# A change to a kernel

A Trainium2 kernel in Tile. Each change is traced through the code before it is run; then its result is given, and at the end why.

## The inputs

From the reference program:

~~~python
D_MODEL = 1024
BATCH = 1
SEQ = 256
DEPTH = 1
GRID_W = 64
CTX_LEN = 256
HEAD_DIM = 64
ATTN_HEADS = 8
ATTN_KV_HEADS = 2
GQA_GROUP = ATTN_HEADS // ATTN_KV_HEADS
RET_HEADS = 8
ATTN_WIDTH = ATTN_HEADS * HEAD_DIM
KV_WIDTH = ATTN_KV_HEADS * HEAD_DIM
RET_WIDTH = RET_HEADS * HEAD_DIM
MIX_WIDTH = ATTN_WIDTH + RET_WIDTH
IN_PROJ_WIDTH = ATTN_WIDTH + 2 * KV_WIDTH + 4 * RET_WIDTH
SPLITS = (ATTN_WIDTH, ATTN_WIDTH + KV_WIDTH, ATTN_WIDTH + 2 * KV_WIDTH,
          ATTN_WIDTH + 2 * KV_WIDTH + RET_WIDTH, ATTN_WIDTH + 2 * KV_WIDTH + 2 * RET_WIDTH,
          ATTN_WIDTH + 2 * KV_WIDTH + 3 * RET_WIDTH)
FFN_HIDDEN = -(-8 * D_MODEL // (3 * 256)) * 256
N_MOD = 6
QBLOCK = 128
RET_CHUNK = 128
ROPE_BASE = 10000.0
ATTN_SCALE = HEAD_DIM ** -0.5
EPS = 1e-6
D_MIX = D_MODEL
HGRN_W = D_MIX // 2
CONV_W = D_MIX - HGRN_W
HGRN_HEADS = 4
HGRN_DV = HGRN_W // HGRN_HEADS
HGRN_DK = 128
HGRN_F = HGRN_HEADS * HGRN_DK
CONV_GROUPS = 8
CONV_K = 3
CHUNK = 64
def setup_inputs(seed=0):
    out = dict(first_inputs(seed))
    for name, value in second_inputs(seed + 1).items():
        if name != "x":
            out[name + "_2"] = value
    return out
def setup_inputs(seed=0):
    import zlib
    import numpy as np
    out = dict(_drawn_inputs(seed))
    spreads = {}
    factors = {'g_post_mix': 2.733,
     'g_post_ffn': 2.841,
     'q_norm_g': 8.0,
     'k_norm_g': 8.0,
     'ffn1_norm_2': 5.902,
     'mix_norm_2': 2.919,
     'lb_param_2': 8.0,
     'hgrn_out_norm_2': 8.0,
     'xattn_norm_2': 8.0,
     'mem_norm_2': 8.0,
     'ffn2_norm_2': 24.046,
     'final_norm_2': 8.085}
    for name, (base, spread) in spreads.items():
        noise = np.random.default_rng([zlib.crc32(name.encode()), seed]).standard_normal(out[name].shape)
        drawn = base * np.exp(spread * noise) if base else spread * noise
        out[name] = __import__('jax').numpy.asarray(drawn.astype(out[name].dtype))
    for name, factor in factors.items():
        out[name] = (out[name] * factor).astype(out[name].dtype)
    return out
~~~

## The kernel

This version passes the check below. Parts that the changes do not touch are left out, as marked.

~~~python
from contextlib import ExitStack
import numpy as np
import concourse.bass as bass
import concourse.tile as tile
from concourse import mybir
from concourse._compat import with_exitstack
F32 = mybir.dt.float32
F32R = mybir.dt.float32r
U32 = mybir.dt.uint32
I32 = mybir.dt.int32
ACTF = mybir.ActivationFunctionType
ALU = mybir.AluOpType
AXX = mybir.AxisListType.X
P = 128
D = 1024
KT = D // P
FF = 2816
NCH = FF // 256
EPS = 1e-6
RING = 8
RAWS = 4
LOOK = 6
AHEAD = 3
PACE = 1.1
COLS = {}
_n = 0
for _name, _w in (("b_mod", 48), ("g_pre_mix", 8), ("g_pre_ffn", 8), ("ffn1_norm_2", 8), ("mix_norm_2", 8),
                  ("xattn_norm_2", 8), ("mem_norm_2", 8), ("ffn2_norm_2", 8), ("c", 8), ("c_ctx", 8),
                  ("lb_param_2", 8), ("conv_w_2", 12)):
    COLS[_name] = _n
    _n += _w
NCOL = _n
ROWS = {}
# ... lines 34 to 39 left out
NROW = _n
K_ID = 0
K_COS = 128
K_SIN = K_COS + 128
K_POS = K_SIN + 128
NKEEP = K_POS + 8
NDIFF = 4 * P
NMASK = 7 * 128
NCONST = NKEEP + NDIFF + NMASK
# ... lines 49 to 74 left out
class Costed:
    def __init__(self, pe):
        self.pe = pe
        self.spent = 0.0
    def matmul(self, out, lhsT, rhs, start, stop):
        n = 1
        for d in rhs.shape[1:]:
            n *= d
        self.spent += n / 2400.0 * (1 if rhs.dtype == F32R else 4) + 0.003
        self.pe.matmul(out=out, lhsT=lhsT, rhs=rhs, start=start, stop=stop)
    def transpose(self, out, in_, ident):
        self.spent += 0.11
        self.pe.transpose(out, in_, ident)
@with_exitstack
def blocks_kernel(ctx: ExitStack, tc: tile.TileContext, a, out):
    nc = tc.nc
    act = nc.scalar.activation
    dve = nc.vector
    pool = nc.gpsimd
    pe = Costed(nc.tensor)
    const = ctx.enter_context(tc.tile_pool(name="const", bufs=1))
    wp = ctx.enter_context(tc.tile_pool(name="wp", bufs=1))
    sp = ctx.enter_context(tc.tile_pool(name="sp", bufs=1))
    ps = ctx.enter_context(tc.tile_pool(name="ps", bufs=1, space=bass.MemoryType.PSUM))
    serial = [0]
    def nm(base):
        serial[0] += 1
        return f"{base}{serial[0]}"
    def k4(shape=(P, D), dt=F32):
        return sp.tile(list(shape), dt, tag="k4", bufs=7, name=nm("k4_"))
    def kr(shape=(P, D), dt=F32):
        return sp.tile(list(shape), dt, tag="row", bufs=2, name=nm("row_"))
    def km(shape=(P, D), dt=F32):
        return sp.tile(list(shape), dt, tag="macc", bufs=2, name=nm("macc_"))
    def k2(shape=(P, 512), dt=F32):
        return sp.tile(list(shape), dt, tag="k2", bufs=12, name=nm("k2_"))
    def k1(shape=(P, 256), dt=F32):
        return sp.tile(list(shape), dt, tag="k1", bufs=4, name=nm("k1_"))
    def kh(shape=(P, 2, P), dt=F32R):
        return sp.tile(list(shape), dt, tag="kh", bufs=6, name=nm("kh_"))
    def sm(n):
        return sp.tile([P, n], F32, tag="sm", bufs=32, name=nm("sm_"), padded_shape=[P, 16])
    def pmm(shape=(P, 512)):
        return ps.tile(list(shape), F32, tag="mm", bufs=2, name=nm("mm_"))
    def ptp(shape=(P, 4, P)):
        return ps.tile(list(shape), F32, tag="tp", bufs=2, name=nm("tp_"))
    def pacc(shape=(P, 512)):
        return ps.tile(list(shape), F32, tag="acc", bufs=4, name=nm("acc_"))
    keep = const.tile([P, NKEEP], F32, name="keep")
    cols = const.tile([P, NCOL], F32, name="cols")
    small = const.tile([P, 144], F32, name="small")
    ident = keep[:, K_ID:K_ID + P]
    x_res = {t: const.tile([P, D], F32, name=f"x_{t}") for t in "AB"}
    ktm = const.tile([P, 8, 256], F32, name="ktm")
    vm = const.tile([P, 2, D], F32, name="vm")
    ones = const.tile([P, P], F32, name="ones")
    def col(name, j):
        o = COLS[name] + j
        return cols[:, o:o + 1]
    def row_src(name):
        o, w = ROWS[name]
        return a["rows"][o:o + w].partition_broadcast(P)
    order = []
    at = {"dma": 0, "use": 0, "cur": -1, "raw": 0, "live": 0, "look": LOOK, "next": 0.0}
    clock = [0.0]
    class Unit:
        def __init__(self, shape, parts, uses, kind="split", cost=0.0):
            self.shape, self.parts, self.uses, self.kind = shape, parts, uses, kind
            self.ok = False
            self.cost = PACE if kind == "split" else 0.0 if kind == "plain" or not parts else cost
            self.index = len(order)
            order.append(self)
        def load(self):
            raw = wp.tile([P, 1024], F32, tag="raw", bufs=RAWS, name=nm("raw_"))
            self.raw = raw.rearrange("p (a b) -> p a b", a=self.shape[0])
            for c0, c1, src in self.parts:
                nc.sync.dma_start(out=self.raw[:, :, c0:c1], in_=src)
        def prepare(self):
            if self.kind == "split":
                hi = wp.tile([P, 1024], F32R, tag="hi", bufs=RING, name=nm("hi_"))
                lo = wp.tile([P, 1024], F32R, tag="lo", bufs=RING, name=nm("lo_"))
                self.hi, self.lo = (z.rearrange("p (a b) -> p a b", a=self.shape[0]) for z in (hi, lo))
                act(out=self.hi, in_=self.raw, func=ACTF.Copy)
                dve.tensor_tensor(out=self.lo, in0=self.raw, in1=self.hi, op=ALU.subtract)
            elif self.kind != "plain":
                self.kind(self)
            self.ok = True
        def get(self):
            assert self.ok
            at["cur"] = max(at["cur"], self.index)
            self.uses -= 1
            if self.uses == 0:
                if self.kind == "split":
                    at["live"] -= 1
                else:
                    at["raw"] -= 1
            return (self.hi, self.lo) if self.kind == "split" else self.raw
    def prefetch():
        while True:
            moved = False
            if at["dma"] < len(order) and (not order[at["dma"]].parts or at["raw"] < RAWS):
                u = order[at["dma"]]
                u.load()
                at["raw"] += bool(u.parts)
                at["dma"] += 1
                moved = True
            if at["use"] < at["dma"] and at["use"] <= at["cur"] + at["look"] and clock[0] >= at["next"]:
                u = order[at["use"]]
                if u.kind != "split" or at["live"] < RING:
                    u.prepare()
                    at["next"] = max(at["next"], clock[0] - 1) + u.cost
                    if u.kind == "split":
                        at["live"] += 1
                    if u.kind != "plain" and u.parts:
                        at["raw"] -= 1
                    if u.kind not in ("plain", "split"):
                        at["cur"] = max(at["cur"], u.index) if at["cur"] == u.index - 1 else at["cur"]
                        skipped.add(u.index)
                    at["use"] += 1
                    moved = True
            while at["cur"] + 1 in skipped:
                at["cur"] += 1
            if not moved:
                return
    skipped = set()
    def w_unit(w, r0, kt, c0, width, uses, kind="split"):
        src = w[r0:r0 + kt * P, c0:c0 + width].rearrange("(k p) c -> p k c", p=P)
        return Unit((kt, width), [(0, width, src)], uses, kind)
    def drive(*gens):
        threads = [[g, 0.0, None, False] for g in gens]
        idle = 0
        while threads:
            prefetch()
            can = [th for th in threads if th[1] <= clock[0] + 1e-6 and (th[2] is None or th[2].ok)]
            strict = [th for th in can if th[2] is None or th[2].index <= at["cur"] or th[3]
                      or at["use"] > min(th[2].index + AHEAD, len(order) - 1)]
            can = strict or can
            if can:
                th = can[0]
            else:
                later = [th[1] for th in threads if th[2] is None or th[2].ok]
                clock[0] = max(clock[0], min(min(later, default=1e9), clock[0] + 0.2))
                idle += 1
                continue
            before = pe.spent
            try:
                delay, need, *urgent = next(th[0])
            except StopIteration:
                threads.remove(th)
                continue
            finally:
                clock[0] += pe.spent - before
            idle = 0 if pe.spent > before else idle + 1
            at["look"] = LOOK + idle // 12
            assert idle < 20000, ("no thread goes on", at, [(th[0].__name__, th[0].gi_frame.f_lineno,
                                  th[2] and (th[2].index, th[2].ok)) for th in threads])
            th[1], th[2], th[3] = clock[0] + delay, need, bool(urgent)
    def until(cond):
        while not cond():
            yield 0.2, None
    def mm3(o, lh, ll, rh, rl, start, stop):
        pe.matmul(out=o, lhsT=lh, rhs=rh, start=start, stop=False)
        pe.matmul(out=o, lhsT=lh, rhs=rl, start=False, stop=False)
        pe.matmul(out=o, lhsT=ll, rhs=rh, start=False, stop=stop)
    def rstd_of(ss, width, n=1):
        v, u, q = sm(n), sm(n), sm(n)
        dve.tensor_scalar(out=v, in0=ss, scalar1=1.0 / width, scalar2=EPS, op0=ALU.mult, op1=ALU.add)
        dve.tensor_scalar(out=u.bitcast(I32), in0=v.bitcast(I32), scalar1=-0.5, scalar2=float(0x5F3759DF),
                          op0=ALU.mult, op1=ALU.add)
        for beta in (3.0, 12.0, 768.0):
            if n == 1:
                dve.scalar_tensor_tensor(out=q, in0=u, scalar=u, in1=v, op0=ALU.mult, op1=ALU.mult)
            else:
                dve.tensor_tensor(out=q, in0=u, in1=u, op=ALU.mult)
                dve.tensor_tensor(out=q, in0=q, in1=v, op=ALU.mult)
            dve.scalar_tensor_tensor(out=u, in0=q, scalar=beta, in1=u, op0=ALU.subtract, op1=ALU.mult)
        dve.tensor_scalar(out=u, in0=u, scalar1=-1.0 / 8192, scalar2=None, op0=ALU.mult)
        return u
    def square_sum(x):
        junk = k4()
        ss = sm(1)
        act(out=junk, in_=x, func=ACTF.Square, accum_out=ss)
        return ss
    def rms(x):
        return rstd_of(square_sum(x), D)
    def t_bank(src, b, m=4):
        t = ptp()
        for j in range(m):
            pe.transpose(t[:, j, :], src[:, (b + j) * P:(b + j + 1) * P], ident)
        return t
    def split_cols(hi, lo, gname, t, b):
        for j in range(4):
            act(out=hi[:, b + j, :], in_=t[:, j, :], func=ACTF.Copy, scale=col(gname, b + j))
        for j in range(4):
            dve.scalar_tensor_tensor(out=lo[:, b + j, :], in0=t[:, j, :], scalar=col(gname, b + j),
                                     in1=hi[:, b + j, :], op0=ALU.mult, op1=ALU.subtract)
    def split_plain(hi, lo, t, b, m=4):
        act(out=hi[:, b:b + m, :], in_=t[:, 0:m, :], func=ACTF.Copy)
        dve.tensor_tensor(out=lo[:, b:b + m, :], in0=t[:, 0:m, :], in1=hi[:, b:b + m, :], op=ALU.subtract)
    def xt_pair():
        return k4((P, 8, P), F32R), k4((P, 8, P), F32R)
    def xj_pair(dt=F32R):
        return tuple(sp.tile([P, 8, 256], dt, tag=f"xj{i}", bufs=1, name=nm(f"xj{i}_")) for i in range(2))
    def bc3(v, n, w):
        return v.unsqueeze(2).to_broadcast([P, n, w])
    def flat(v):
        return v.rearrange("p a b -> p (a b)")
    w_mod, w_in, w_out, wkv = a["w_mod"][0], a["w_in"][0], a["w_out"][0], a["w_kv_mem_2"][0]
    w_in2 = a["w_in_2"][0]
    accs = {}
    done = set()
    x_in = {}
    def mod_unit(j, kt):
        def consume(u):
            for c in ((0, 1) if j < 2 else (0,)):
                s = csil[:, 8 * c + kt:8 * c + kt + 1]
                if kt == 0:
                    accs[j, c] = km()
                    dve.tensor_scalar(out=accs[j, c], in0=u.raw[:, 0, :], scalar1=s, scalar2=None, op0=ALU.mult)
                else:
                    dve.scalar_tensor_tensor(out=accs[j, c], in0=u.raw[:, 0, :], scalar=s, in1=accs[j, c],
                                             op0=ALU.mult, op1=ALU.add)
            if kt == 7:
                done.add(("sum", j))
        Unit((1, D), [(0, D, w_mod[kt * P:(kt + 1) * P, j * D:(j + 1) * D])], 1, consume, 2.2 if j < 2 else PACE)
    def load_x(t):
        def consume(u):
            done.add(("x", t))
        i = "ABCD".index(t)
        src = a["x"] if t in "AB" else a["ctx"]
        u = Unit(None, [], 1, consume)
        def load():
            x_in[t] = x_res[t] if t in "AB" else k4()
            nc.sync.dma_start(out=x_in[t], in_=src[0, (i % 2) * P:(i % 2 + 1) * P, :])
        u.load = load
    mods = [(j, kt) for j in range(6) for kt in range(8)]
    def some_mod(n=1):
        for _ in range(n):
            if mods:
                mod_unit(*mods.pop(0))
    u_vm, u_km = [], []
    for kt in range(8):
        u_vm.append(w_unit(wkv, kt * P, 1, D, D, 1, "plain"))
        some_mod()
        if kt in (1, 2, 3, 4):
            load_x("CDAB"[kt - 1])
    for j in range(8):
        u_km.append(w_unit(wkv, 0, 8, j * P, P, 1, "plain"))
        some_mod(2 if j in (1, 2, 3) else 1 if j in (0, 4) else 0)
    def group(c0, uses):
        g = []
        for i in range(4):
            g.append(w_unit(w_in, 256 * i, 2, c0, 512, uses))
            some_mod()
        return g
    u_kv = [w_unit(w_in, 512 * i, 4, 512, 256, 4) for i in range(2)]
    u_qa, u_kr, u_vr, u_qr, u_gr = group(0, 2), group(1280, 4), group(1792, 4), group(768, 2), group(2304, 2)
    def units8(w, rows=range(8), mod=False):
        g = []
        for i in rows:
            g.append(w_unit(w, P * i, 1, 0, D, 2))
            if mod and len(mods) > 8:
                some_mod()
        return g
    def ffn_units(parts_in, w_down):
        gu, dn = [], [None] * NCH
        def down(c):
            dn[c] = [w_unit(w_down, 256 * c + P * k, 1, 0, D, 2) for k in range(2)]
        for c in range(NCH):
            quad = []
            for i in range(4):
                r = slice(256 * i, 256 * (i + 1))
                parts = []
                for q, (w, off) in enumerate(parts_in):
                    src = w[r, off + 256 * c:off + 256 * (c + 1)].rearrange("(k p) c -> p k c", p=P)
                    parts.append((256 * q, 256 * (q + 1), src))
                quad.append(Unit((2, 512), parts, 2))
            gu.append(quad)
            some_mod()
            if c > 0:
                down(c - 1)
        down(NCH - 1)
        return gu, dn
    def units2(c0):
        return [[w_unit(w_in2, 0, 8, c0 + 256 * i + P * b, P, 1) for b in range(2)] for i in range(2)]
    u_out = units8(w_out, mod=True)
    f0 = ffn_units([(a["w_ffn_in"][0], 0), (a["w_ffn_in"][0], FF)], a["w_ffn_out"][0])
    f1 = ffn_units([(a["ffn1_gate_2"][0], 0), (a["ffn1_up_2"][0], 0)], a["ffn1_down_2"][0])
    u_zi = [w_unit(w_in2, 256 * i, 2, 1024, 512, 2) for i in range(4)]
    u_zg = [w_unit(w_in2, 256 * i, 2, 1536, 512, 2) for i in range(4)]
    u_zf, u_zq, u_zc, u_zu, u_zb = units2(512), units2(0), units2(2560), units2(3072), units2(2048)
    u_out2 = units8(a["w_out_2"][0], (4, 5, 6, 7, 0, 1, 2, 3))
# ... lines 367 to 369 left out
    nc.scalar.dma_start(out=cols, in_=a["cols"])
    mem_t = [k4() for _ in range(2)]
    for i in range(2):
        nc.sync.dma_start(out=mem_t[i], in_=a["mem_2"][0, i * P:(i + 1) * P, :])
# ... lines 374 to 377 left out
    csil = const.tile([P, 16], F32, name="csil")
    act(out=csil, in_=cols[:, COLS["c"]:COLS["c"] + 16], func=ACTF.Silu)
    modc = const.tile([P, 6, 2, 8], F32, name="modc")
    xt, xsT = {}, {}
# ... lines 382 to 393 left out
    for i in range(2):
        act(out=k4(), in_=mem_t[i], func=ACTF.Square, accum_out=mem_ss[:, i:i + 1])
    def memory():
        acc = [[pacc() for _ in range(2)] for _ in range(2)]
        for kt in range(8):
            yield 0, u_vm[kt]
            w = u_vm[kt].get()
            for i in range(2):
                for h in range(2):
                    s = slice(h * 512, (h + 1) * 512)
                    pe.matmul(out=acc[i][h], lhsT=m32[i][:, kt, :], rhs=w[:, 0, s], start=(kt == 0), stop=(kt == 7))
            if kt == 5:
                mem_r = rstd_of(mem_ss, D, 2)
        rows = k1((P, 2, P))
        for i in range(2):
            for h in range(2):
                act(out=vm[:, i, h * 512:(h + 1) * 512], in_=acc[i][h], func=ACTF.Copy, scale=mem_r[:, i:i + 1])
            pool.tensor_scalar(out=rows[:, i, :], in0=ident, scalar1=mem_r[:, i:i + 1], scalar2=None, op0=ALU.mult)
        rbc = k1()
        for j in range(8):
            yield 0, u_km[j]
            w = u_km[j].get()
            if j == 1:
                t = ptp((P, 256))
                pe.matmul(out=t, lhsT=ones, rhs=flat(rows), start=True, stop=True)
                act(out=rbc, in_=t, func=ACTF.Copy)
            if j % 2 == 0:
                o = pmm((P, 2, 256))
            for i in range(2):
                for k in range(8):
                    pe.matmul(out=o[:, j % 2, i * P:(i + 1) * P], lhsT=w[:, k, :], rhs=m32[i][:, k, :],
                              start=(k == 0), stop=(k == 7))
            if j % 2 == 1:
                dve.tensor_tensor(out=ktm[:, j - 1:j + 1, :], in0=o, in1=rbc.unsqueeze(1).to_broadcast([P, 2, 256]),
                                  op=ALU.mult)
        done.add("memory")
    def inputs():
        ss = sm(4)
        for i, t in enumerate("CDAB"):
            yield from until(lambda: ("x", t) in done)
            act(out=kr(), in_=x_in[t], func=ACTF.Square, accum_out=ss[:, i:i + 1])
        yield 2, None
        r = rstd_of(ss, D, 4)
        for i, t in enumerate("CDAB"):
            xs = k4()
            act(out=xs, in_=x_in[t], func=ACTF.Copy, scale=r[:, i:i + 1])
            yield 4, None
            y = k4((P, 8, P))
            for b in (0, 4):
                act(out=y[:, b:b + 4, :], in_=t_bank(xs, b), func=ACTF.Copy)
                yield 0.5, None
            xsT[t] = y
    def mod_cols(j):
        for c in ((0, 1) if j < 2 else (0,)):
            acc = accs.pop((j, c))
            t = ptp((P, 8))
            for k in range(8):
                pe.matmul(out=t[:, k:k + 1], lhsT=acc[:, k * P:(k + 1) * P], rhs=ones[:, 0:1], start=True, stop=True)
            b = cols[:, COLS["b_mod"] + 8 * j:COLS["b_mod"] + 8 * j + 8]
            dve.tensor_tensor(out=modc[:, j, c, :], in0=t, in1=b, op=ALU.add)
    def mod_scale(j, gname):
        for c in ((0, 1) if j < 2 else (0,)):
            g = cols[:, COLS[gname]:COLS[gname] + 8]
            dve.scalar_tensor_tensor(out=modc[:, j, c, :], in0=modc[:, j, c, :], scalar=1.0, in1=g,
                                     op0=ALU.add, op1=ALU.mult)
    gtg = {}
    def mod_row(j, name, bname, gname):
        acc = accs.pop((j, 0))
        b = km()
        nc.scalar.dma_start(out=b, in_=row_src(bname))
        g = kr()
        nc.scalar.dma_start(out=g, in_=row_src(gname))
        yield 2.5, None
        for h in range(2):
            s = slice(h * 512, (h + 1) * 512)
            t = ptp((P, 512))
            pe.matmul(out=t, lhsT=ones, rhs=acc[:, s], start=True, stop=True)
            dve.tensor_tensor(out=b[:, s], in0=t, in1=b[:, s], op=ALU.add)
            dve.tensor_tensor(out=g[:, s], in0=g[:, s], in1=b[:, s], op=ALU.mult)
            yield 0, None
        gtg[name] = g
    def modulation():
        for j in range(6):
            yield from until(lambda: ("sum", j) in done)
            if j == 2:
                yield from mod_row(2, "m", "b_gt_m", "g_post_mix")
            elif j == 5:
                yield from mod_row(5, "f", "b_gt_f", "g_post_ffn")
            else:
                yield 1.2, None
                mod_cols(j)
                if j in (1, 4):
                    mod_scale(j, "g_pre_mix" if j == 1 else "g_pre_ffn")
            done.add(("mod", j))
    mod_thread = modulation()
    def modulated(hi, lo, src, j, c, b):
        y = k2((P, 4, P))
        for i in range(4):
            s1, s2 = modc[:, j + 1, c, b + i:b + i + 1], modc[:, j, c, b + i:b + i + 1]
            dve.tensor_scalar(out=y[:, i, :], in0=src[:, i, :], scalar1=s1, scalar2=s2, op0=ALU.mult, op1=ALU.add)
        act(out=hi[:, b:b + 4, :], in_=y, func=ACTF.Copy)
        dve.tensor_tensor(out=lo[:, b:b + 4, :], in0=y, in1=hi[:, b:b + 4, :], op=ALU.subtract)
    lg = const.tile([P, 16], F32, name="lg")
    dec = const.tile([P, 8, 8], F32, name="dec")
    rope = const.tile([P, 3, 2, 2, 64], F32, name="rope")
    lb = const.tile([P, 3, 4], F32, name="lb")
    def small_tables():
        yield 12, None
        act(out=lg, in_=small[:, 128:144], func=ACTF.Exp)
        pool.tensor_scalar(out=lg, in0=lg, scalar1=-1.0, scalar2=None, op0=ALU.mult)
        for i in range(8):
            half = 0 if i in (0, 1, 4, 5) else 8
            pool.tensor_scalar(out=dec[:, i, :], in0=lg[:, half:half + 8], scalar1=keep[:, K_POS + i:K_POS + i + 1],
                               scalar2=None, op0=ALU.mult)
        e = sm(8)
        l0, l1 = (cols[:, COLS["lb_param_2"] + 4 * i:COLS["lb_param_2"] + 4 * i + 4] for i in range(2))
        dve.tensor_tensor(out=lb[:, 0, :], in0=l0, in1=l1, op=ALU.max)
        dve.tensor_tensor(out=e[:, 0:4], in0=l0, in1=lb[:, 0, :], op=ALU.subtract)
        dve.tensor_tensor(out=e[:, 4:8], in0=l1, in1=lb[:, 0, :], op=ALU.subtract)
        for i in range(2):
            cos = keep[:, K_COS + 64 * i:K_COS + 64 * i + 64]
            sin = keep[:, K_SIN + 64 * i:K_SIN + 64 * i + 64]
            for q in range(2):
                g = small[:, 64 * q:64 * q + 64]
                pool.tensor_tensor(out=rope[:, q, i, 0, :], in0=cos, in1=g, op=ALU.mult)
                pool.tensor_tensor(out=rope[:, q, i, 1, 0:32], in0=sin[:, 0:32], in1=g[:, 32:64], op=ALU.mult)
                pool.tensor_tensor(out=rope[:, q, i, 1, 32:64], in0=sin[:, 32:64], in1=g[:, 0:32], op=ALU.mult)
            pool.tensor_scalar(out=rope[:, 2, i, 0, :], in0=cos, scalar1=0.125, scalar2=None, op0=ALU.mult)
            pool.tensor_scalar(out=rope[:, 2, i, 1, :], in0=sin, scalar1=0.125, scalar2=None, op0=ALU.mult)
        yield 8, None
        act(out=e, in_=e, func=ACTF.Exp)
        act(out=dec, in_=dec, func=ACTF.Exp)
        dve.tensor_scalar(out=dec[:, 4:8, :], in0=dec[:, 4:8, :], scalar1=0.125, scalar2=None, op0=ALU.mult)
        dve.tensor_tensor(out=lb[:, 2, :], in0=e[:, 0:4], in1=e[:, 4:8], op=ALU.add)
        dve.reciprocal(out=lb[:, 2, :], in_=lb[:, 2, :])
        dve.tensor_tensor(out=lb[:, 0, :], in0=e[:, 0:4], in1=lb[:, 2, :], op=ALU.mult)
        dve.tensor_scalar(out=lb[:, 1, :], in0=lb[:, 0, :], scalar1=-1.0, scalar2=1.0, op0=ALU.mult, op1=ALU.add)
    def tables(kind, i):
        if kind == "r":
            return keep[:, K_COS + 64 * i:K_COS + 64 * i + 64], keep[:, K_SIN + 64 * i:K_SIN + 64 * i + 64]
        return rope[:, kind, i, 0, :], rope[:, kind, i, 1, :]
    def do_rope(dst, src, n, kind, i):
        t1, t2 = tables(kind, i)
        tmp = k2((P, n, 64))
        def bc(t, w):
            return t.unsqueeze(1).to_broadcast([P, n, w])
        dve.tensor_tensor(out=dst, in0=src, in1=bc(t1, 64), op=ALU.mult)
        dve.tensor_tensor(out=tmp[:, :, 0:32], in0=src[:, :, 32:64], in1=bc(t2[:, 0:32], 32), op=ALU.mult)
        dve.tensor_tensor(out=tmp[:, :, 32:64], in0=src[:, :, 0:32], in1=bc(t2[:, 32:64], 32), op=ALU.mult)
        dve.tensor_tensor(out=dst, in0=dst, in1=tmp, op=ALU.add)
    def head_squares(ss, src, n, width):
        sq = k2((P, n, width))
        act(out=sq, in_=src, func=ACTF.Square)
        dve.tensor_reduce(out=ss, in_=sq, axis=AXX, op=ALU.add)
    st = {}
    def proj(t, units, width, delay=0):
        o = pacc((P, width))
        kt = 0
        for u in units:
            yield delay, u
            delay = 0
            hi, lo = u.get()
            for k in range(u.shape[0]):
                mm3(o, xt[t][0][:, kt, :], xt[t][1][:, kt, :], hi[:, k, :], lo[:, k, :], kt == 0, kt == 7)
                kt += 1
        st["o"] = o
    def v3(o):
        return o.rearrange("p (n d) -> p n d", d=64)
    key_tile = {"C": 0, "D": 1, "A": 2, "B": 3}
    qT, vr, gr, kfb, att_o, att_l, attT, retT = {}, {}, {}, {}, {}, {}, {}, {}
    def projections():
        yield from until(lambda: ("mod", 1) in done and "B" in xsT)
        jh, jl = xj_pair()
        for i, t in enumerate("CDAB"):
            xt[t] = (jh[:, :, i * P:(i + 1) * P], jl[:, :, i * P:(i + 1) * P]) if i < 2 else xt_pair()
            for b in (0, 4):
                modulated(*xt[t], xsT[t][:, b:b + 4, :], 0, 0 if t in "AB" else 1, b)
        st["kT"], st["va"] = kT, va = k2((P, 4, P)), k2((P, 4, P))
        kss, kk = sm(8), {}
        for t in "CDAB":
            yield from proj(t, u_kv, 256, 3 if t == "C" else 0)
            o = st["o"]
            i = key_tile[t]
            act(out=va[:, i, :], in_=o[:, 128:256], func=ACTF.Copy)
            k3 = v3(o[:, 0:128])
            head_squares(kss[:, 2 * i:2 * i + 2], k3, 2, 64)
            kk[t] = k1((P, 2, 64))
            if t in "CD":
                kn = small[:, 64:128].unsqueeze(1).to_broadcast([P, 2, 64])
                dve.tensor_tensor(out=kk[t], in0=k3, in1=kn, op=ALU.mult)
            else:
                do_rope(kk[t], k3, 2, 1, i - 2)
        kr_ = rstd_of(kss, 64, 8)
        for t in "CDAB":
            i = key_tile[t]
            dve.tensor_tensor(out=kk[t], in0=kk[t], in1=bc3(kr_[:, 2 * i:2 * i + 2], 2, 64), op=ALU.mult)
        qss, q1 = sm(16), {}
        for i, t in enumerate("AB"):
            yield from proj(t, u_qa, 512)
            o = v3(st["o"])
            if t == "A":
                tb = ptp()
                for u in "CDAB":
                    pe.transpose(tb[:, key_tile[u], :], flat(kk[u]), ident)
                act(out=kT, in_=tb, func=ACTF.Copy)
# ... lines 599 to 602 left out
        q2 = {}
        for i, t in enumerate("AB"):
            q2[t] = k2((P, 4, 2, 64))
            r = qr_[:, 8 * i:8 * i + 8].rearrange("p (g j) -> p g j", g=2)
            dve.tensor_tensor(out=q2[t].rearrange("p j g d -> p g j d"),
                              in0=q1[t].rearrange("p (g j) d -> p g j d", g=2),
                              in1=r.unsqueeze(3).to_broadcast([P, 2, 4, 64]), op=ALU.mult)
        st["krT"] = krT = k4((P, 4, 256))
        for i, t in enumerate("CDAB"):
            yield from proj(t, u_kr, 512)
            o = v3(st["o"])
            if t in "CD":
                u = "AB"[i]
                tb = t_bank(q2[u].rearrange("p j g d -> p (j g d)"), 0)
                qT[u] = k2((P, 4, P))
                act(out=qT[u], in_=tb, func=ACTF.Copy)
                kfb[t] = k4((P, 8, 2, 64))
                for b in range(2):
                    dve.tensor_tensor(out=kfb[t][:, :, b, :], in0=o, in1=bc3(dec[:, 4 + 2 * b + i, :], 8, 64),
# ... lines 622 to 650 left out
        done.add("gr")
    def attention(t):
        yield from until(lambda: "q" in done)
        kT, va = st["kT"], st["va"]
        att_o[t] = pacc((P, 8, 64))
        att_l[t] = sm(8)
        for h in range(8):
            g, j = divmod(h, 4)
            s = pmm()
            sl = slice(64 * g, 64 * g + 64)
            pe.matmul(out=s, lhsT=qT[t][sl, j, :], rhs=flat(kT[sl]), start=True, stop=True)
            m = sm(1)
            dve.tensor_reduce(out=m, in_=s, axis=AXX, op=ALU.max)
            dve.tensor_scalar(out=m, in0=m, scalar1=-0.125, scalar2=None, op0=ALU.mult)
            p = k2()
            act(out=p, in_=s, func=ACTF.Exp, scale=0.125, bias=m, accum_out=att_l[t][:, h:h + 1])
            yield 3.2, None
            tb = t_bank(p, 0)
            pT = k2((P, 4, P))
            act(out=pT, in_=tb, func=ACTF.Copy)
            yield 1.8, None
            for i in range(4):
                pe.matmul(out=att_o[t][:, h, :], lhsT=pT[:, i, :], rhs=va[:, i, 64 * g:64 * g + 64],
                          start=(i == 0), stop=(i == 3))
        r = sm(8)
        dve.reciprocal(out=r, in_=att_l[t])
        y = k2((P, 8, 64))
        dve.tensor_tensor(out=y, in0=att_o[t], in1=bc3(r, 8, 64), op=ALU.mult)
        yield 1.5, None
        attT[t] = (k2((P, 4, P), F32R), k2((P, 4, P), F32R))
        split_plain(*attT[t], t_bank(flat(y), 0), 0)
        done.add(("att", t))
    def retention():
        yield from until(lambda: "qr" in done)
        qq, state, krT = st["qq"], st["state"], st["krT"]
# ... lines 686 to 738 left out
        mu, ss, y = sm(16), sm(16), {}
# ... lines 740 to 752 left out
        for t in "AB":
# ... lines 754 to 756 left out
            yield 0, None
    def lin8(units, parts, acc, delay=0, wait=None):
        for kt, u in enumerate(units):
            if kt == 4 and wait:
                yield from until(wait)
                delay = 1.0
            yield delay, u, True
# ... lines 764 to 770 left out
        ss = sm(2)
# ... lines 772 to 781 left out
    def add_res(t, acc, scale=None):
        for h in range(2):
            s = slice(h * 512, (h + 1) * 512)
            if scale is None:
                dve.tensor_tensor(out=x_res[t][:, s], in0=x_res[t][:, s], in1=acc[h], op=ALU.add)
            else:
                dve.scalar_tensor_tensor(out=x_res[t][:, s], in0=acc[h], scalar=scale, in1=x_res[t][:, s],
                                         op0=ALU.mult, op1=ALU.add)
# ... lines 790 to 792 left out
        def turn(c):
            hv = hvs.pop(c)
            hts[c] = (kh(), kh())
            split_plain(*hts[c], t_bank(hv, 0, 2), 0, 2)
# ... lines 797 to 831 left out
    def norm_t(t, gname):
        xh, xl = xt_pair()
        yield 0.7, None
        split_cols(xh, xl, gname, t_bank(x_res[t], 0), 0)
        yield 0.2, None
        split_cols(xh, xl, gname, t_bank(x_res[t], 4), 4)
        st[t] = xh, xl, rms(x_res[t])
    def scaled(t):
        r = rms(x_res[t])
        xs = k4()
        for h in range(2):
            s = slice(h * 512, (h + 1) * 512)
            act(out=xs[:, s], in_=x_res[t][:, s], func=ACTF.Copy, scale=r)
        return xs
    def pacc2():
        return [pacc() for _ in range(2)]
    hj, vi, sg = {}, {}, {}
    def seg1(t):
        yield from until(lambda: ("att", t) in done and (t == "A" and "gr" in done or "ret_o" in done))
        acc = pacc2()
        yield from lin8(u_out, lambda k: tuple(z[:, k % 4, :] for z in (attT[t] if k < 4 else retT[t])), acc, 1.0,
                        lambda: t in retT)
        post(t, acc, gtg["m"])
        xs = scaled(t)
        yield from until(lambda: ("mod", 4) in done)
        xh, xl = xt_pair()
        yield 8, None
        for b in (0, 4):
            modulated(xh, xl, t_bank(xs, b), 3, 0, b)
            yield 0.5, None
        acc = pacc2()
        yield from ffn(xh, xl, f0, 1.0, acc, 2)
        yield from until(lambda: ("mod", 5) in done)
        post(t, acc, gtg["f"])
        yield 4, None
        yield from norm_t(t, "ffn1_norm_2")
        xh, xl, r = st[t]
        acc = pacc2()
        yield from ffn(xh, xl, f1, r, acc, 1.5)
        add_res(t, acc, 0.5)
        xs = scaled(t)
        if not hj:
            hj["h"], hj["l"] = xj_pair()
            hj["row"] = kr((P, 512))
            nc.scalar.dma_start(out=hj["row"], in_=row_src("hgrn_out_norm_2"))
        i = "AB".index(t)
        c = slice(i * P, (i + 1) * P)
        xt[t] = (hj["h"][:, :, c], hj["l"][:, :, c])
        yield 5, None
        for b in (0, 4):
            split_cols(*xt[t], "mix_norm_2", t_bank(xs, b), b)
            yield 0.2, None
        done.add(("hj", t))
        for u, kind in ((u_zi, 0), (u_zg, 1)):
            yield from proj(t, u, 512, 1.5 if kind == 0 else 0)
            y = k2()
            if kind == 0:
                act(out=y, in_=st["o"], func=ACTF.Copy)
                vi[t] = y
            else:
                act(out=y, in_=st["o"], func=ACTF.Silu)
                dve.tensor_tensor(out=y, in0=y, in1=hj["row"], op=ALU.mult)
                sg[t] = y
        done.add(("z", t))
    yhT = {}
    def joint(us):
# ... lines 898 to 905 left out
        st["o"] = o
    def joints():
        yield from until(lambda: ("z", "A") in done and ("z", "B") in done)
        fT, kbT, qaT = k4((P, 4, 256)), k4((P, 4, 256)), k4((P, 4, 256))
        for i, u in enumerate(u_zf):
            yield from joint(u)
            s = slice(2 * i, 2 * i + 2)
            act(out=fT[:, s, :], in_=st["o"], func=ACTF.Sigmoid)
            for h in range(2 * i, 2 * i + 2):
                dve.tensor_scalar(out=fT[:, h, :], in0=fT[:, h, :], scalar1=lb[:, 1, h:h + 1],
                                  scalar2=lb[:, 0, h:h + 1], op0=ALU.mult, op1=ALU.add)
            dve.tensor_scalar(out=kbT[:, s, :], in0=fT[:, s, :], scalar1=-1.0, scalar2=1.0, op0=ALU.mult, op1=ALU.add)
        for i, u in enumerate(u_zq):
            yield from joint(u)
            s = slice(2 * i, 2 * i + 2)
            act(out=qaT[:, s, :], in_=st["o"], func=ACTF.Silu)
            dve.tensor_scalar(out=qaT[:, s, :], in0=qaT[:, s, :], scalar1=128.0 ** -0.5, scalar2=None, op0=ALU.mult)
        st["hgrn"] = fT, kbT, qaT
        done.add("hgrn")
        pz, cv = k4((P, 4, 256)), k4((P, 4, 256))
        for i, u in enumerate(u_zc):
            yield from joint(u)
            act(out=pz[:, 2 * i:2 * i + 2, :], in_=st["o"], func=ACTF.Copy)
        for i, u in enumerate(u_zu):
            yield from joint(u)
            s = slice(2 * i, 2 * i + 2)
            dve.tensor_tensor(out=pz[:, s, :], in0=pz[:, s, :], in1=st["o"], op=ALU.mult)
            for j in range(2 * i, 2 * i + 2):
                cw = [cols[:, COLS["conv_w_2"] + 3 * j + q:COLS["conv_w_2"] + 3 * j + q + 1] for q in range(3)]
                dve.tensor_scalar(out=cv[:, j, :], in0=pz[:, j, :], scalar1=cw[2], scalar2=None, op0=ALU.mult)
                for q, d in ((1, 1), (0, 2)):
                    dve.scalar_tensor_tensor(out=cv[:, j, d:], in0=pz[:, j, 0:256 - d], scalar=cw[q],
                                             in1=cv[:, j, d:], op0=ALU.mult, op1=ALU.add)
        yc = k4((P, 4, 256), F32R), k4((P, 4, 256), F32R)
        for i, u in enumerate(u_zb):
            yield from joint(u)
            s = slice(2 * i, 2 * i + 2)
            dve.tensor_tensor(out=cv[:, s, :], in0=cv[:, s, :], in1=st["o"], op=ALU.mult)
            act(out=yc[0][:, s, :], in_=cv[:, s, :], func=ACTF.Copy)
            dve.tensor_tensor(out=yc[1][:, s, :], in0=cv[:, s, :], in1=yc[0][:, s, :], op=ALU.subtract)
        st["yc"] = yc
        done.add("conv")
    def hgrn():
        yield from until(lambda: "hgrn" in done)
        fT, kbT, qaT = st["hgrn"]
# ... lines 951 to 1001 left out
    fin = {}
    def seg2(t):
        i = "AB".index(t)
        c = slice(i * P, (i + 1) * P)
        yield from until(lambda: "conv" in done)
        acc = pacc2()
        def parts(k):
            if k < 4:
                return tuple(z[:, k, c] for z in st["yc"])
            return tuple(z[:, k - 4, :] for z in yhT[t])
# ... lines 1012 to 1028 left out
        for hp in range(2):
            s = pmm((P, 2, 256))
            for b in range(2):
                h = 2 * hp + b
                for k in range(2):
                    pe.matmul(out=s[:, b, :], lhsT=qmT[:, 2 * h + k, :], rhs=ktm[:, 2 * h + k, :],
                              start=(k == 0), stop=(k == 1))
            m = sm(2)
            dve.tensor_reduce(out=m, in_=s, axis=AXX, op=ALU.max)
            dve.tensor_scalar(out=m, in0=m, scalar1=-0.0625, scalar2=None, op0=ALU.mult)
            p[hp] = k2((P, 2, 256))
            for b in range(2):
                h = 2 * hp + b
                act(out=p[hp][:, b, :], in_=s[:, b, :], func=ACTF.Exp, scale=0.0625, bias=m[:, b:b + 1],
                    accum_out=l[:, h:h + 1])
            yield 0, None
        for hp in range(2):
# ... lines 1046 to 1049 left out
            for b in range(2):
                h = 2 * hp + b
                for k in range(2):
                    pe.matmul(out=acc[hp][:, b, :], lhsT=pT[:, 2 * b + k, :], rhs=vm[:, k, h * 256:(h + 1) * 256],
                              start=(k == 0), stop=(k == 1))
        rl = sm(4)
        dve.reciprocal(out=rl, in_=l)
        y = k4((P, 4, 256))
        for hp in range(2):
            dve.tensor_tensor(out=y[:, 2 * hp:2 * hp + 2, :], in0=acc[hp], in1=bc3(rl[:, 2 * hp:2 * hp + 2], 2, 256),
                              op=ALU.mult)
        yield 0.9, None
        yh, yl = xt_pair()
        for b in (0, 4):
            split_plain(yh, yl, t_bank(flat(y), b), b)
            yield 0.3, None
        acc = pacc2()
        yield from lin8(u_om, lambda k: (yh[:, k, :], yl[:, k, :]), acc, 1.0)
        add_res(t, acc)
        yield from norm_t(t, "ffn2_norm_2")
        xh, xl, r = st[t]
        acc = pacc2()
        if not fin:
            fin["g"] = kr()
            nc.scalar.dma_start(out=fin["g"], in_=row_src("final_norm_2"))
        yield from ffn(xh, xl, f2, r, acc, 1.5)
        add_res(t, acc, 0.5)
        r = rms(x_res[t])
        y = k4()
        dve.scalar_tensor_tensor(out=y, in0=x_res[t], scalar=r, in1=fin["g"], op0=ALU.mult, op1=ALU.mult)
        nc.scalar.dma_start(out=out[0, c, :], in_=y)
    drive(mod_thread, small_tables(), inputs(), attention("A"), attention("B"), retention(), seg1("A"), seg1("B"),
          memory(), projections(), hgrn(), joints(), seg2("A"), seg2("B"))
_BIG = ["x", "ctx", "w_mod", "w_in", "w_out", "w_ffn_in", "w_ffn_out", "mem_2", "ffn1_gate_2", "ffn1_up_2",
        "ffn1_down_2", "w_in_2", "w_out_2", "w_q_mem_2", "w_kv_mem_2", "w_o_mem_2", "ffn2_gate_2", "ffn2_up_2",
        "ffn2_down_2"]
def pack(inputs):
    cols = np.zeros((P, NCOL), np.float32)
    for name, o in COLS.items():
        v = np.asarray(inputs[name])
        if name == "conv_w_2":
            w = v.reshape(4, P, 3).transpose(1, 0, 2).reshape(P, 12)
        else:
            w = v.reshape(-1, P).T
        cols[:, o:o + w.shape[1]] = w
    rows = np.zeros((NROW,), np.float32)
    b_mod = np.asarray(inputs["b_mod"]).reshape(6, D)
    for name, (o, w) in ROWS.items():
        if name == "b_gt_m":
# ... lines 1099 to 1101 left out
        else:
            rows[o:o + w] = np.asarray(inputs[name]).reshape(-1)
    return cols, rows
def kernel(**inputs):
    import concourse.bacc as _bacc
    from concourse.bass_utils import run_bass_kernel_spmd as _run
    nc = _bacc.Bacc("TRN2", target_bir_lowering=False, num_devices=1)
    data = {name: np.ascontiguousarray(inputs[name]) for name in _BIG}
    data["cols"], data["rows"] = pack(inputs)
    data["consts"] = shape_constants()
    arrays, args = {}, {}
    for name, v in data.items():
        arrays[f"in_{name}_dram"] = v
        args[name] = nc.dram_tensor(f"in_{name}_dram", v.shape, mybir.dt.from_np(v.dtype), kind="ExternalInput").ap()
    out = nc.dram_tensor("out_0_dram", (1, 256, D), F32, kind="ExternalOutput").ap()
    with tile.TileContext(nc) as tc:
        with tc.manual_schedule():
            blocks_kernel(tc, args, out)
    r = _run(nc, [arrays], core_ids=[0])
    return r.results[0]["out_0_dram"]
MANUAL = True
~~~

## The check

Each version is built for the chip and then run in the instruction-level simulator with its race detector on. The run must end, and the outputs must be finite and agree with the reference within bounds. A version can fail by a data race, a semaphore race, a deadlock, NaN or inf, wrong values, a read of memory that it has not written, or a refusal by the build. The simulator fills memory that was never written with NaN and refuses most reads of bytes that still belong to an earlier tile. Tile gives a tile its slot at its first write; tiles of one tag take their slots in the order in which the code first writes them, while other ready work may be reordered; a deadlock over slots is found when the kernel is built.

## Change 1, to the kernel above

~~~diff
--- before.py
+++ after.py
@@ -17,7 +17,7 @@
 FF = 2816
 NCH = FF // 256
 EPS = 1e-6
-RING = 8
+RING = 7
 RAWS = 4
 LOOK = 6
 AHEAD = 3
@@ -101,7 +101,7 @@
         serial[0] += 1
         return f"{base}{serial[0]}"
     def k4(shape=(P, D), dt=F32):
-        return sp.tile(list(shape), dt, tag="k4", bufs=7, name=nm("k4_"))
+        return sp.tile(list(shape), dt, tag="k4", bufs=9, name=nm("k4_"))
     def kr(shape=(P, D), dt=F32):
         return sp.tile(list(shape), dt, tag="row", bufs=2, name=nm("row_"))
     def km(shape=(P, D), dt=F32):
@@ -135,17 +135,26 @@
         o, w = ROWS[name]
         return a["rows"][o:o + w].partition_broadcast(P)
     order = []
-    at = {"dma": 0, "use": 0, "cur": -1, "raw": 0, "live": 0, "look": LOOK, "next": 0.0}
+    at = {"dma": 0, "use": 0, "cur": -1, "look": LOOK, "next": 0.0}
+    live = {"raw": 0, "hi": 0, "lo": 0}
     clock = [0.0]
     class Unit:
-        def __init__(self, shape, parts, uses, kind="split", cost=0.0):
-            self.shape, self.parts, self.uses, self.kind = shape, parts, uses, kind
+        def __init__(self, shape, parts, uses, kind="split", cost=0.0, early=False):
+            self.shape, self.parts, self.uses, self.kind, self.early = shape, parts, uses, kind, early
             self.ok = False
             self.cost = PACE if kind == "split" else 0.0 if kind == "plain" or not parts else cost
             self.index = len(order)
             order.append(self)
+        def room(self):
+            if not self.parts:
+                return True
+            if self.early:
+                return min(live["hi"], live["lo"]) < RING
+            return live["raw"] < RAWS
         def load(self):
-            raw = wp.tile([P, 1024], F32, tag="raw", bufs=RAWS, name=nm("raw_"))
+            self.tag = min(("hi", "lo"), key=live.get) if self.early else "raw"
+            live[self.tag] += 1
+            raw = wp.tile([P, 1024], F32, tag=self.tag, bufs=RAWS if self.tag == "raw" else RING, name=nm("raw_"))
             self.raw = raw.rearrange("p (a b) -> p a b", a=self.shape[0])
             for c0, c1, src in self.parts:
                 nc.sync.dma_start(out=self.raw[:, :, c0:c1], in_=src)
@@ -156,37 +165,33 @@
                 self.hi, self.lo = (z.rearrange("p (a b) -> p a b", a=self.shape[0]) for z in (hi, lo))
                 act(out=self.hi, in_=self.raw, func=ACTF.Copy)
                 dve.tensor_tensor(out=self.lo, in0=self.raw, in1=self.hi, op=ALU.subtract)
+                live["hi"] += 1
+                live["lo"] += 1
             elif self.kind != "plain":
                 self.kind(self)
+            if self.kind != "plain" and self.parts:
+                live[self.tag] -= 1
             self.ok = True
         def get(self):
             assert self.ok
             at["cur"] = max(at["cur"], self.index)
             self.uses -= 1
             if self.uses == 0:
-                if self.kind == "split":
-                    at["live"] -= 1
-                else:
-                    at["raw"] -= 1
+                for tag in ("hi", "lo") if self.kind == "split" else (self.tag,):
+                    live[tag] -= 1
             return (self.hi, self.lo) if self.kind == "split" else self.raw
     def prefetch():
         while True:
             moved = False
-            if at["dma"] < len(order) and (not order[at["dma"]].parts or at["raw"] < RAWS):
-                u = order[at["dma"]]
-                u.load()
-                at["raw"] += bool(u.parts)
+            if at["dma"] < len(order) and order[at["dma"]].room():
+                order[at["dma"]].load()
                 at["dma"] += 1
                 moved = True
             if at["use"] < at["dma"] and at["use"] <= at["cur"] + at["look"] and clock[0] >= at["next"]:
                 u = order[at["use"]]
-                if u.kind != "split" or at["live"] < RING:
+                if u.kind != "split" or max(live["hi"], live["lo"]) < RING:
                     u.prepare()
                     at["next"] = max(at["next"], clock[0] - 1) + u.cost
-                    if u.kind == "split":
-                        at["live"] += 1
-                    if u.kind != "plain" and u.parts:
-                        at["raw"] -= 1
                     if u.kind not in ("plain", "split"):
                         at["cur"] = max(at["cur"], u.index) if at["cur"] == u.index - 1 else at["cur"]
                         skipped.add(u.index)
@@ -197,9 +202,9 @@
             if not moved:
                 return
     skipped = set()
-    def w_unit(w, r0, kt, c0, width, uses, kind="split"):
+    def w_unit(w, r0, kt, c0, width, uses, kind="split", early=False):
         src = w[r0:r0 + kt * P, c0:c0 + width].rearrange("(k p) c -> p k c", p=P)
-        return Unit((kt, width), [(0, width, src)], uses, kind)
+        return Unit((kt, width), [(0, width, src)], uses, kind, early=early)
     def drive(*gens):
         threads = [[g, 0.0, None, False] for g in gens]
         idle = 0
@@ -289,14 +294,15 @@
             for c in ((0, 1) if j < 2 else (0,)):
                 s = csil[:, 8 * c + kt:8 * c + kt + 1]
                 if kt == 0:
-                    accs[j, c] = km()
+                    accs[j, c] = kr() if j == 1 else km()
                     dve.tensor_scalar(out=accs[j, c], in0=u.raw[:, 0, :], scalar1=s, scalar2=None, op0=ALU.mult)
                 else:
                     dve.scalar_tensor_tensor(out=accs[j, c], in0=u.raw[:, 0, :], scalar=s, in1=accs[j, c],
                                              op0=ALU.mult, op1=ALU.add)
             if kt == 7:
                 done.add(("sum", j))
-        Unit((1, D), [(0, D, w_mod[kt * P:(kt + 1) * P, j * D:(j + 1) * D])], 1, consume, 2.2 if j < 2 else PACE)
+        Unit((1, D), [(0, D, w_mod[kt * P:(kt + 1) * P, j * D:(j + 1) * D])], 1, consume, 2.2 if j < 2 else PACE,
+             j < 2)
     def load_x(t):
         def consume(u):
             done.add(("x", t))
@@ -314,18 +320,21 @@
                 mod_unit(*mods.pop(0))
     u_vm, u_km = [], []
     for kt in range(8):
-        u_vm.append(w_unit(wkv, kt * P, 1, D, D, 1, "plain"))
-        some_mod()
-        if kt in (1, 2, 3, 4):
-            load_x("CDAB"[kt - 1])
-    for j in range(8):
-        u_km.append(w_unit(wkv, 0, 8, j * P, P, 1, "plain"))
-        some_mod(2 if j in (1, 2, 3) else 1 if j in (0, 4) else 0)
+        u_vm.append(w_unit(wkv, kt * P, 1, D, D, 1, "plain", early=True))
+        some_mod(2)
+        if kt in (2, 3, 4, 5):
+            load_x("CDAB"[kt - 2])
+    def key_unit(n=1):
+        for _ in range(n):
+            u_km.append(w_unit(wkv, 0, 8, len(u_km) * P, P, 1, "plain"))
+    key_unit(2)
     def group(c0, uses):
         g = []
         for i in range(4):
             g.append(w_unit(w_in, 256 * i, 2, c0, 512, uses))
             some_mod()
+            if i % 2 and len(u_km) < 8:
+                key_unit()
         return g
     u_kv = [w_unit(w_in, 512 * i, 4, 512, 256, 4) for i in range(2)]
     u_qa, u_kr, u_vr, u_qr, u_gr = group(0, 2), group(1280, 4), group(1792, 4), group(768, 2), group(2304, 2)
@@ -431,7 +440,7 @@
         ss = sm(4)
         for i, t in enumerate("CDAB"):
             yield from until(lambda: ("x", t) in done)
-            act(out=kr(), in_=x_in[t], func=ACTF.Square, accum_out=ss[:, i:i + 1])
+            act(out=k4(), in_=x_in[t], func=ACTF.Square, accum_out=ss[:, i:i + 1])
         yield 2, None
         r = rstd_of(ss, D, 4)
         for i, t in enumerate("CDAB"):
@@ -475,12 +484,16 @@
     def modulation():
         for j in range(6):
             yield from until(lambda: ("sum", j) in done)
+            if j == 0:
+                continue
             if j == 2:
                 yield from mod_row(2, "m", "b_gt_m", "g_post_mix")
             elif j == 5:
                 yield from mod_row(5, "f", "b_gt_f", "g_post_ffn")
             else:
                 yield 1.2, None
+                if j == 1:
+                    mod_cols(0)
                 mod_cols(j)
                 if j in (1, 4):
                     mod_scale(j, "g_pre_mix" if j == 1 else "g_pre_ffn")
@@ -561,16 +574,20 @@
         return o.rearrange("p (n d) -> p n d", d=64)
     key_tile = {"C": 0, "D": 1, "A": 2, "B": 3}
     qT, vr, gr, kfb, att_o, att_l, attT, retT = {}, {}, {}, {}, {}, {}, {}, {}
-    def projections():
-        yield from until(lambda: ("mod", 1) in done and "B" in xsT)
+    def mixer_inputs():
+        yield from until(lambda: ("mod", 1) in done)
         jh, jl = xj_pair()
         for i, t in enumerate("CDAB"):
-            xt[t] = (jh[:, :, i * P:(i + 1) * P], jl[:, :, i * P:(i + 1) * P]) if i < 2 else xt_pair()
+            yield from until(lambda: t in xsT)
+            z = (jh[:, :, i * P:(i + 1) * P], jl[:, :, i * P:(i + 1) * P]) if i < 2 else xt_pair()
             for b in (0, 4):
-                modulated(*xt[t], xsT[t][:, b:b + 4, :], 0, 0 if t in "AB" else 1, b)
+                modulated(*z, xsT[t][:, b:b + 4, :], 0, 0 if t in "AB" else 1, b)
+            xt[t] = z
+    def projections():
         st["kT"], st["va"] = kT, va = k2((P, 4, P)), k2((P, 4, P))
         kss, kk = sm(8), {}
         for t in "CDAB":
+            yield from until(lambda: t in xt)
             yield from proj(t, u_kv, 256, 3 if t == "C" else 0)
             o = st["o"]
             i = key_tile[t]
@@ -1078,8 +1095,8 @@
         y = k4()
         dve.scalar_tensor_tensor(out=y, in0=x_res[t], scalar=r, in1=fin["g"], op0=ALU.mult, op1=ALU.mult)
         nc.scalar.dma_start(out=out[0, c, :], in_=y)
-    drive(mod_thread, small_tables(), inputs(), attention("A"), attention("B"), retention(), seg1("A"), seg1("B"),
-          memory(), projections(), hgrn(), joints(), seg2("A"), seg2("B"))
+    drive(mod_thread, small_tables(), inputs(), mixer_inputs(), attention("A"), attention("B"), retention(), seg1("A"), seg1("B"),
+          projections(), memory(), hgrn(), joints(), seg2("A"), seg2("B"))
 _BIG = ["x", "ctx", "w_mod", "w_in", "w_out", "w_ffn_in", "w_ffn_out", "mem_2", "ffn1_gate_2", "ffn1_up_2",
         "ffn1_down_2", "w_in_2", "w_out_2", "w_q_mem_2", "w_kv_mem_2", "w_o_mem_2", "ffn2_gate_2", "ffn2_up_2",
         "ffn2_down_2"]
~~~

### Trace

1. Hunks in order.
- `RING = 7`: `hi` and `lo` lose one 4 KiB slot each. `k4` goes from `bufs=7` to 9. Net change is -8 + 8 = 0 KiB per partition.
- `at["raw"]` and `at["live"]` become `live` per tag. `room()` is new, and `load()` picks `hi`, `lo` or `raw`.
- `prepare`, `get` and `prefetch` move the counting.
- `accs[1, c]` moves from tag `macc` to `row`.
- All 16 mod units with j < 2 and the eight `u_vm` become early. Two mod units follow each `u_vm`.
- `u_km`: two units stand before `u_kv`, and six sit inside `group`.
- The `inputs` square junk moves from `row` to `k4`.
- `modulation` does `mod_cols(0)` together with `mod_cols(1)`.
- `mixer_inputs` is split off `projections`, and `memory` is listed after `projections`.
- Untouched tags: `k1` (4), `k2`, `kh`, `sm`, and PSUM `mm` 2, `tp` 2, `acc` 4.

2. Counting in `live`. An early unit adds one to its tag in `load`. A mod unit subtracts it in `prepare`, by `if self.kind != "plain" and self.parts`. A plain unit subtracts it in `get`. A split unit subtracts `raw` and adds `hi` and `lo` in `prepare`, then subtracts both at the last `get`. The `load_x` units have no parts, so `self.tag` is never read. First trip: indices 0 to 8 (vm, mod, mod, three times) fill `hi`/`lo` to 5/4. Fourteen early units fill both rings, and the fifteenth waits for `room()`. The first split unit is index 30, after every mod of j < 2 has been prepared. The counts are consistent.

3. Unit indices. vm0 is 0, vm7 is 25, mods (1,6) and (1,7) are 26 and 27, km0 and km1 are 28 and 29, and `u_kv` is 30 and 31. Then come qa0 32, qa1 34, km2 36, qa2 37, qa3 39, km3 41, kr0 42, kr1 44, km4 46, kr3 49, km5 51, vr0 52. km6 follows vr1 and km7 follows vr3. That makes 2 + 6 = 8 key units, so `u_km[7]` exists.

4. Can `accs[2, 0] = km()` come while both `macc` slots still hold j = 0? mod (2,0) is index 33. After (1,7) the paced units kv0, kv1 and qa0 stand first. `max(at["next"], clock[0] - 1) + u.cost` lets about one paced unit through per `prefetch`. The `mod_thread` is first in `drive` and needs one poll and a 1.2 delay. So `mod_cols(0)` is emitted before (2,0). `row` holds two accumulators until `mod_cols(1)`, and its next printed user is `mod_row`, later in the same thread. Closed.

5. PSUM `acc`. `memory` holds all four slots until the copies into `vm`, which follow `u_vm[7].get()` with no yield. `projections` first writes `acc` on `u_kv`, after `xt["C"]`, which needs mod (1,7), prepared after vm7. With delay 0, `memory` takes vm7 as soon as it is ok, so the four slots are freed first.

6. `k4`. `m32` is allocated in left-out lines; two slots are taken for it here. They now live until km7. In `inputs` the peak is m32 2 + `xsT` 4 + `xs` 1 = 7. In `mixer_inputs` at B it is 2 + 2 + 1 + 2 = 7. Nine slots exist, so the enlargement covers exactly this.

7. Reads of new or moved data. `modulated` reads `modc` for j = 0 and 1, both written before `done.add(("mod", 1))`. `xt[t] = z` is set after both halves are emitted, and `projections` waits on `t in xt`. `("mod", 0)` is no longer added; the printed waits name 1, 4 and 5 only. No unwritten read appears here.

8. Which other tiles of `memory` now live longer? `rows = k1((P, 2, P))` is read by the matmul at j == 1. `rbc = k1()` is first written at j == 1 by `act(out=rbc, in_=t, func=ACTF.Copy)`, and read at j = 1, 3, 5 and 7 by `in1=rbc.unsqueeze(1)...`. Before the change all eight key units preceded `u_kv`. Now the j = 7 read comes after km7, behind vr3.

9. The other printed user of `k1` is `kk[t] = k1((P, 2, 64))`, once for each of C, D, A and B. All four live until `pe.transpose(tb[:, key_tile[u], :], flat(kk[u]), ident)`, emitted when the qa projection for A ends. So the question is whether five tiles ever need the four slots of `bufs=4`.
- km0 and km1 precede `u_kv` in index and are consumed before it in practice, because the kv projection starts with delay 3 after `xt["C"]`. `rbc` therefore takes a slot and `rows` is released.
- `kk["C"]`, `kk["D"]` and `kk["A"]` take the other three.
- `kk["B"]`, first written by `do_rope`, finds none free.
The five are simultaneously live: `rbc` has reads due after km3, km5 and km7, and C, D and A wait for the common transposes.

10. If `rbc` were instead written after some `kk`, would that help? Five lifetimes would still overlap: four `kk` until the transposes, and `rbc` past them. Either `rbc` or `kk["B"]` is the fifth. `rbc` escapes only if first written after the transposes, which needs km1 left unread through the kv phase and qa A. `memory` has delay 0 and index 29 is at or below `cur` by then, so it is strict whenever `projections` is not ready. The 3 µs delay alone gives it its turn.

11. Can the wait resolve by itself? `kk["B"]` needs `rbc` released, hence the VectorE multiply at j = 7, hence the matmuls on km7. In the emitted stream those stand after the transposes on TensorE, and `tc.manual_schedule()` keeps each engine's instructions in the order written. The transposes read `kk["B"]`. On VectorE, whose order `tc.manual_schedule()` keeps too, the j = 7 multiply also stands after the blocked `do_rope`. This is a cycle.

12. Could reordering of ready work at build lift km7 ahead? The pair's output `o = pmm((P, 2, 256))` is in tag `mm`, whose tiles are first written in code order. `attention` also takes `s = pmm()`, and those scores read `kT`, copied from `tb`, which holds the transposed `kk["B"]`. If attention starts before km6, as its place ahead of `memory` and the wait on `"q"` suggest, the `mm` order alone blocks km6. The line adding `"q"` is left out, so this second link is only likely. The first link, program order on two engines, does not need it.

13. Remaining places, briefly. With 7 ring slots, `u_out`, `u_zi` + `u_zg` and `u_out2` (8 units, 2 uses) make thread A wait for thread B. B's printed conditions need nothing more from A there, so this does not stall. `hi` and `lo` mix F32 and F32R of equal size, as `k4` does through `xt_pair`. DMA into SBUF slots is legal.

14. Weighing. The counts for `hi`, `lo`, `raw`, `macc`, `row`, `acc` and `k4` hold. The `k1` tag was left at four while the lifetime of `rbc` was stretched across the four `kk` tiles. The fifth tile waits on a read that is ordered behind itself. The forecast is a slot deadlock found when the kernel is built; the remaining doubt is how far the builder may reorder.

Verdict before the run: it deadlocks (chance of passing: 7 in 100).

### Result

The version deadlocked.

~~~text
DeadlockException: Deadlock detected!
Tile k1_150_789 (needed by I-791, InstTensorTensor from kernel.py::553) is waiting for a slot of tag 'k1' of pool 'sp' (bufs=4); all of that tag's slots are held by k1_102_536, k1_119_626, k1_136_719, k1_67_355.
Tile raw_157_817 (needed by I-818, InstDMACopy from kernel.py::160) is waiting for a slot of tag 'raw' of pool 'wp' (bufs=4); all of that tag's slots are held by raw_123_635, raw_124_654, raw_125_657, raw_148_771.
If the tiles on a line above must be live at the same time, raise bufs= for their tag or give some of them another tag.
  line 1134, in kernel: with tile.TileContext(nc) as tc:
~~~

## Trying a fix

Steps 8 to 11 found it: `k1_150_789` at I-791 is `kk["B"]`; `k1_102_536`, `k1_119_626`, `k1_136_719` are the other three, and `k1_67_355` is `memory`'s tile. The raw line likely follows. Memory's tiles need slots outside `k1`; `kh` matches in size and idles until `ffn`.

~~~diff
--- before.py
+++ after.py
@@ -414,10 +414,10 @@
             if kt == 5:
                 mem_r = rstd_of(mem_ss, D, 2)
-        rows = k1((P, 2, P))
+        rows = kh((P, 2, P), F32)
         for i in range(2):
             for h in range(2):
                 act(out=vm[:, i, h * 512:(h + 1) * 512], in_=acc[i][h], func=ACTF.Copy, scale=mem_r[:, i:i + 1])
             pool.tensor_scalar(out=rows[:, i, :], in0=ident, scalar1=mem_r[:, i:i + 1], scalar2=None, op0=ALU.mult)
-        rbc = k1()
+        rbc = kh((P, 256), F32)
         for j in range(8):
             yield 0, u_km[j]
~~~

With `rows` and `rbc` in `kh`, the four `kk` tiles fit the four `k1` slots. Both tags hold 1 KiB tiles, so the space total stays, and two of six `kh` slots are taken before `ffn` starts. An earlier user of `kh` in left-out lines is the smaller risk. The larger one is a second stall that this one hid: `o` keeps an `mm` slot from km6 to km7, and `m32` fills `k4` to nine. Both counts appear to close. Chance of passing: 82 in 100.

The patched version passed the check.

The pass confirms that the stall over `k1` is gone and that no stall over `kh`, `mm` or `k4` followed. The patch edits no `raw` line, so that wait was a consequence. It cures the fault, gives up nothing of the change and touches no check. The try's "idles until `ffn`" and "`m32` fills `k4` to nine" rest partly on left-out lines. "Both tags hold 1 KiB tiles" is loose: a `kk` tile has 512 bytes in a 1 KiB slot. The try's "need slots outside `k1`" is too strong: the message also offers a larger `bufs`, and moving `rbc` alone was not run.

## Why change 1 failed

The rule comes from the message and the code: tag `k1` has `bufs=4`, and a slot is reusable only after every reader of its tile. A tile that is read to the end of a loop counts against its tag until the last iteration, wherever that iteration now stands. In the earlier passing kernel all eight `u_km` preceded `u_kv`, and `memory()` preceded `projections()`, which protected the tag.

On a chip. The build stops while the instructions are being ordered, so no program exists and nothing reaches a chip.

The trace in hindsight. The forecast was right. Steps 8 and 9 decided it, by the lifetime of `rbc` and the count of five tiles.

Step 2 is false twice. "fill `hi`/`lo` to 5/4" should be 4/4: the first `prefetch` also prepares index 1, which gives its slot back. "the fifteenth waits" should be the sixteenth (index 18): 15 early units load, one is already released, and 14 stay live.

Step 6 rests on a guess for `m32`. Step 12 rests on the unprinted line for `"q"`; the message does not mention `mm`, and the patched version passes with `mm` as it was. Step 10 argued from likely thread order; the low serial in `k1_67_355` fits a tile of `memory`, but the message names no variable.

The result settles the doubt about reordering: none rescued the build. The `raw` line was not foreseen.

To carry over. When a change moves a loop's later iterations behind another thread's work, recount the slots of every tag holding a tile that the loop reads to its end, here `rbc` beside the four `kk` tiles.
